# A change to a kernel

A Trainium2 kernel in Tile. Each change is traced through the code before it is run; then its result is given, and at the end why.

## The inputs

From the reference program:

~~~python
D_MODEL = 1024
BATCH = 1
SEQ = 2048
DEPTH = 1
HEAD_DIM = D_MODEL // 16
ATTN_HEADS = 6
ATTN_WIDTH = ATTN_HEADS * HEAD_DIM
ATTN_PATTERNS = ((128, 1), (512, 4), (2048, 16))
HEADS_PER_PATTERN = ATTN_HEADS // len(ATTN_PATTERNS)
CONV_GROUPS = 4
CONV_WIDTH = CONV_GROUPS * HEAD_DIM
CONV_TAPS = 31
LRU_HEADS = 6
LRU_WIDTH = LRU_HEADS * HEAD_DIM
LRU_CONV_TAPS = 4
LRU_C = 8.0
MIX_WIDTH = ATTN_WIDTH + CONV_WIDTH + LRU_WIDTH
D_FF = 4 * D_MODEL
RMS_EPS = 1e-6
LN_EPS = 1e-5
Q0 = 0
K0 = Q0 + ATTN_WIDTH
V0 = K0 + ATTN_WIDTH
CA0 = V0 + ATTN_WIDTH
CG0 = CA0 + CONV_WIDTH
LG0 = CG0 + CONV_WIDTH
LX0 = LG0 + LRU_WIDTH
IN_COLS = LX0 + LRU_WIDTH
kernel_name = "hymba_style_conv_dilattn_rglru_block"
_drawn_inputs = setup_inputs
def setup_inputs(seed: int = 0) -> dict:
    key = jax.random.key(seed)
    ks = jax.random.split(key, 20)
    n = jax.random.normal
    f32 = jnp.float32
    x = n(ks[0], (BATCH, SEQ, D_MODEL), f32)
    norm1_g = 1.0 + 0.02 * n(ks[1], (DEPTH, D_MODEL), f32)
    w_in = n(ks[2], (DEPTH, D_MODEL, IN_COLS), f32) * D_MODEL ** -0.5
    conv_dw_w = n(ks[3], (DEPTH, CONV_TAPS, CONV_WIDTH), f32) * CONV_TAPS ** -0.5
    conv_dw_b = 0.02 * n(ks[4], (DEPTH, CONV_WIDTH), f32)
    conv_ln_g = 1.0 + 0.02 * n(ks[5], (DEPTH, CONV_WIDTH), f32)
    conv_ln_b = 0.02 * n(ks[6], (DEPTH, CONV_WIDTH), f32)
    lru_conv_w = n(ks[7], (DEPTH, LRU_CONV_TAPS, LRU_WIDTH), f32) * LRU_CONV_TAPS ** -0.5
    lru_conv_b = 0.02 * n(ks[8], (DEPTH, LRU_WIDTH), f32)
    blk = LRU_WIDTH // LRU_HEADS
    lru_wa = n(ks[9], (DEPTH, LRU_HEADS, blk, blk), f32) * blk ** -0.5
    lru_ba = 0.02 * n(ks[10], (DEPTH, LRU_WIDTH), f32)
    lru_wx = n(ks[11], (DEPTH, LRU_HEADS, blk, blk), f32) * blk ** -0.5
    lru_bx = 0.02 * n(ks[12], (DEPTH, LRU_WIDTH), f32)
    a_c = jax.random.uniform(ks[13], (DEPTH, LRU_WIDTH), f32, 0.9, 0.999)
    a0 = a_c ** (1.0 / LRU_C)
    lru_lambda = jnp.log(a0) - jnp.log1p(-a0)
    w_out = n(ks[14], (DEPTH, MIX_WIDTH, D_MODEL), f32) * MIX_WIDTH ** -0.5
    norm2_g = 1.0 + 0.02 * n(ks[15], (DEPTH, D_MODEL), f32)
    w_up = n(ks[16], (DEPTH, D_MODEL, D_FF), f32) * D_MODEL ** -0.5
    w_down = n(ks[17], (DEPTH, D_FF, D_MODEL), f32) * D_FF ** -0.5
    final_g = 1.0 + 0.02 * n(ks[18], (D_MODEL,), f32)
    return {"x": x, "norm1_g": norm1_g, "w_in": w_in, "conv_dw_w": conv_dw_w, "conv_dw_b": conv_dw_b,
            "conv_ln_g": conv_ln_g, "conv_ln_b": conv_ln_b, "lru_conv_w": lru_conv_w, "lru_conv_b": lru_conv_b,
            "lru_wa": lru_wa, "lru_ba": lru_ba, "lru_wx": lru_wx, "lru_bx": lru_bx, "lru_lambda": lru_lambda,
            "w_out": w_out, "norm2_g": norm2_g, "w_up": w_up, "w_down": w_down, "final_g": final_g}
def setup_inputs(seed=0):
    import zlib
    import numpy as np
    out = dict(_drawn_inputs(seed))
    spreads = {}
    factors = {'norm1_g': 5.126,
     'conv_dw_b': 31.836,
     'conv_ln_g': 59.464,
     'conv_ln_b': 64.0,
     'lru_ba': 21.866,
     'lru_bx': 43.41,
     'norm2_g': 10.456,
     'final_g': 25.334,
     'lru_conv_b': 5.156}
    for name, (base, spread) in spreads.items():
        noise = np.random.default_rng([zlib.crc32(name.encode()), seed]).standard_normal(out[name].shape)
        drawn = base * np.exp(spread * noise) if base else spread * noise
        out[name] = __import__('jax').numpy.asarray(drawn.astype(out[name].dtype))
    for name, factor in factors.items():
        out[name] = (out[name] * factor).astype(out[name].dtype)
    return out
~~~

## The kernel

This version passes the check below.

~~~python
import numpy as np
import concourse.bass as bass
import concourse.tile as tile
from concourse import mybir
F32 = mybir.dt.float32
F32R = mybir.dt.float32r
AF = mybir.ActivationFunctionType
OP = mybir.AluOpType
PSUM = bass.MemoryType.PSUM
P = 128
D = 1024
S = 2048
HS = 1024
NB = 512
KT = D // P
F = 4096
HD = 64
CH = 4
TCKW = {"schedule_with_timeline_sim": False}
NCHUNK = F // P // CH
RMS_EPS = 1e-6
LN_EPS = 1e-5
TAPS = 31
LTAPS = 4
PATTERNS = ((128, 1), (512, 4), (2048, 16))
MASK = -1.0e30
LOW = -10_000_000
Q_T, K_T, V_T, CA_T, CG_T, LG_T, LX_T = 0, 3, 6, 9, 11, 13, 16
MIX_ORDER = [3, 4, 5, 6, 7, 0, 1, 2]
COLUMN_ORDER = [11, 9, 12, 10, 0, 3, 6, 1, 4, 7, 2, 5, 8, 16, 13, 17, 14, 18, 15]
VEC = {}
_n = 0
for _name, _w in (("norm1_g", KT), ("norm2_g", KT), ("final_g", KT), ("conv_dw_w", 2 * TAPS), ("conv_dw_b", 2),
                  ("conv_ln_g", 2), ("conv_ln_b", 2), ("lru_conv_w", 3 * LTAPS), ("lru_conv_b", 3),
                  ("lru_ba", 3), ("lru_bx", 3), ("lru_lambda", 3)):
    VEC[_name] = (_n, _w)
    _n += _w
VEC_N = _n
CONST_N = 6 * 256 + P
def shape_constants():
    c = np.zeros((P, CONST_N), np.float32)
    slopes = (2.0 ** (-8.0 * np.arange(1, 7) / 6)).astype(np.float32)
    i = np.arange(P)[:, None]
    j = np.arange(P)[None, :]
    for g, (window, dil) in enumerate(PATTERNS):
        if g < 2:
            prev, prev_ok = i + P - j, (i + P - j) <= window // dil
            own, own_ok = i - j, (i - j) >= 0
        else:
            same = (i // 64) == (j // 64)
            prev, prev_ok = 64 + (i % 64) - (j % 64), same
            own, own_ok = (i % 64) - (j % 64), same & ((i % 64) >= (j % 64))
        for h in range(2):
            s = slopes[2 * g + h]
            for n, (dist, ok) in enumerate(((prev, prev_ok), (own, own_ok))):
                bias = -s * (dil * dist).astype(np.float32)
                at = (2 * g + h) * 256 + n * P
                c[:, at:at + P] = np.where(ok, bias, np.float32(MASK))
    c[:, 6 * 256:] = np.eye(P, dtype=np.float32)
    return c
def body(tc, xt, w_in, w_out, w_up, w_down, vecs, lru_wa, lru_wx, consts, out):
    nc = tc.nc
    pools = []
    def pool(name, bufs, space=None):
        kw = {} if space is None else {"space": space}
        cm = tc.tile_pool(name=name, bufs=bufs, **kw)
        p = cm.__enter__()
        pools.append(cm)
        return p
    cst = pool("cst", 1)
    sp_ = pool("slots", 24)
    rp = pool("raw", 5)
    wp = pool("wsplit", 4)
    tp = pool("tmp", 3)
    rrp = pool("rows", 2)
    mp = pool("mix", 11)
    pm = pool("pmain", 4, PSUM)
    px = pool("pattn", 3, PSUM)
    pc = pool("pconv", 1, PSUM)
    head = pool("head", 1)
    def slot():
        return sp_.tile([P, HS], F32R, name="slot", tag="S")
    def acc_tile():
        return accp.tile([P, HS], F32, name="acc", tag="ACC")
    def z_tile():
        return head.tile([P, HS], F32, name="z", tag="Z", bufs=3)
    def wide_tile():
        return head.tile([P, HS + 32], F32, name="wide", tag="W", bufs=5)
    def work(h):
        return wide_tile() if h == 0 else mtile()
    def raw_tile():
        return rp.tile([P, NB], F32, name="raw", tag="RAW")
    def tmp_tile():
        return tp.tile([P, NB], F32, name="tmp", tag="T")
    def row_tile():
        return rrp.tile([P, HS], F32, name="row", tag="RR")
    def mtile():
        return mp.tile([P, 544], F32, name="m", tag="M")
    def main_bank():
        return pm.tile([P, NB], F32, name="mm", tag="mm")
    def mix_bank():
        return px.tile([P, NB], F32, name="mb", tag="mb")
    def conv_bank():
        return pc.tile([P, NB], F32, name="cb", tag="cb")
    def low():
        return tc.high_priority(offset=LOW)
    def first():
        return tc.high_priority()
    zscr = tc.dram_tile([9, P, S], F32, name="zscr")
    uscr = tc.dram_tile([2, P, S + 32], F32, name="uscr")
    lscr = tc.dram_tile([3, P, S + 32], F32, name="lscr")
    gscr = tc.dram_tile([3, P, S], F32, name="gscr")
    oscr = tc.dram_tile([3, P, S], F32, name="oscr")
    mscr = tc.dram_tile([8, P, S], F32, name="mscr")
    vec = cst.tile([P, VEC_N], F32, name="vec")
    nc.sync.dma_start(vec, vecs)
    con = cst.tile([P, CONST_N], F32, name="con")
    ident = con[:, 6 * 256:]
    ones_d = cst.tile([P, P], F32, name="ones_d")
    nc.gpsimd.memset(ones_d, 1.0 / D)
    ones_c = cst.tile([P, P], F32, name="ones_c")
    nc.gpsimd.memset(ones_c, 1.0 / 256)
    eps_r = cst.tile([P, 1], F32, name="eps_r")
    nc.gpsimd.memset(eps_r, RMS_EPS)
    eps_l = cst.tile([P, 1], F32, name="eps_l")
    nc.gpsimd.memset(eps_l, LN_EPS)
    wab = cst.tile([P, 6 * P], F32, name="wab")
    splus = cst.tile([P, 16], F32, name="splus")
    mcol = [cst.tile([P, 48], F32, name=f"mcol{h}") for h in range(2)]
    ncol = [cst.tile([P, 48], F32, name=f"ncol{h}") for h in range(2)]
    lcol = [cst.tile([P, 48], F32, name=f"lcol{h}") for h in range(2)]
    def v(name, i=0, n=1):
        at = VEC[name][0] + i
        return vec[:, at:at + n]
    def setup():
        nc.sync.dma_start(con, consts)
        nc.gpsimd.memset(wab, 0.0)
        for m, w in enumerate((lru_wa, lru_wx)):
            for t in range(3):
                for j in range(2):
                    at = (m * 3 + t) * P + j * HD
                    nc.sync.dma_start(wab[j * HD:(j + 1) * HD, at:at + HD], w[2 * t + j])
        zero = cst.tile([P, 32], F32, name="zero")
        nc.gpsimd.memset(zero, 0.0)
        for t in range(2):
            nc.sync.dma_start(uscr[t][:, 0:32], zero)
        for t in range(3):
            nc.sync.dma_start(lscr[t][:, 0:32], zero)
        lam = v("lru_lambda", 0, 3)
        w = [splus[:, 3 * i:3 * i + 3] for i in range(5)]
        nc.scalar.activation(w[0], lam, AF.Abs)
        nc.scalar.activation(w[0], w[0], AF.Exp, scale=-1.0)
        nc.vector.tensor_scalar(w[1], w[0], 2.0, None, op0=OP.add)
        nc.vector.reciprocal(w[1], w[1])
        nc.vector.tensor_tensor(w[0], w[0], w[1], OP.mult)
        nc.vector.tensor_tensor(w[1], w[0], w[0], OP.mult)
        nc.vector.memset(w[2], 1.0 / 19)
        for n in range(17, 0, -2):
            nc.vector.tensor_tensor(w[2], w[2], w[1], OP.mult)
            nc.vector.tensor_scalar(w[2], w[2], 1.0 / n, None, op0=OP.add)
        nc.vector.scalar_tensor_tensor(w[2], w[2], 2.0, w[0], op0=OP.mult, op1=OP.mult)
        nc.vector.tensor_scalar(w[3], lam, -1.0, 0.0, op0=OP.mult, op1=OP.max)
        nc.vector.tensor_add(w[2], w[2], w[3])
        nc.vector.tensor_scalar(w[3], w[2], 8.0, None, op0=OP.mult)
        nc.vector.tensor_scalar(w[4], w[2], -8.0, None, op0=OP.mult)
    def split(raw, h, l, scale=None):
        if scale is None:
            nc.scalar.copy(h, raw)
            nc.vector.tensor_sub(l, raw, h.bitcast(F32))
        else:
            nc.scalar.activation(h, raw, AF.Copy, scale=scale)
            nc.vector.scalar_tensor_tensor(l, raw, scale, h.bitcast(F32), op0=OP.mult, op1=OP.subtract)
    def load_w(src):
        raw = raw_tile()
        nc.sync.dma_start(raw, src)
        h = wp.tile([P, NB], F32R, name="wh", tag="WH")
        l = wp.tile([P, NB], F32R, name="wl", tag="WL")
        split(raw, h, l)
        return h, l
    def products(banks, w, n, a, first_, last_):
        wh, wl = w
        ah, al = a
        sl = slice(n * P, (n + 1) * P)
        for b, bank in enumerate(banks):
            cols = slice(b * NB, (b + 1) * NB)
            nc.tensor.matmul(bank, wh[:, sl], ah[:, cols], start=first_, stop=False)
        for b, bank in enumerate(banks):
            cols = slice(b * NB, (b + 1) * NB)
            nc.tensor.matmul(bank, wh[:, sl], al[:, cols], start=False, stop=False)
        for b, bank in enumerate(banks):
            cols = slice(b * NB, (b + 1) * NB)
            nc.tensor.matmul(bank, wl[:, sl], ah[:, cols], start=False, stop=last_)
    def sum_squares(sq, k, blk, src):
        cols = slice(blk * NB, (blk + 1) * NB)
        if k == 0:
            nc.scalar.activation(sq[:, cols], src, AF.Square)
        else:
            t = tmp_tile()
            nc.scalar.activation(t, src, AF.Square)
            nc.vector.tensor_add(sq[:, cols], sq[:, cols], t)
    def mean_bank(sq, blk):
        bank = main_bank()
        with first():
            nc.tensor.matmul(bank, ones_d, sq[:, blk * NB:(blk + 1) * NB], start=True, stop=True)
        return bank
    def groups(tiles, first_pair, last_pair):
        out_, i = [], 0
        n = len(tiles)
        if first_pair:
            out_.append(tiles[:2])
            i = 2
        stop = n - 2 if last_pair else n
        while i < stop:
            out_.append(tiles[i:i + 1])
            i += 1
        if last_pair:
            out_.append(tiles[stop:])
        return out_
    def project(src, group, acts, nk, evac):
        banks = [[main_bank() for _ in range(2)] for _ in group]
        w = {}
        for k in range(nk):
            for i, t in enumerate(group):
                if k % 4 == 0:
                    w[i] = load_w(src(t, k // 4))
                products(banks[i], w[i], k % 4, acts[k], k == 0, k == nk - 1)
        for i, t in enumerate(group):
            evac(t, banks[i])
    def inproj(h):
        acts = []
        sq = row_tile()
        for k in range(KT):
            hh, ll = slot(), slot()
            for blk in range(2):
                cols = slice(blk * NB, (blk + 1) * NB)
                raw = raw_tile()
                nc.sync.dma_start(raw, xt[k][:, h * HS + blk * NB:h * HS + (blk + 1) * NB])
                split(raw, hh[:, cols], ll[:, cols], v("norm1_g", k))
                sum_squares(sq, k, blk, raw)
            acts.append((hh, ll))
        r1 = row_tile()
        for blk in range(2):
            cols = slice(blk * NB, (blk + 1) * NB)
            bank = mean_bank(sq, blk)
            nc.scalar.activation(r1[:, cols], bank, AF.Sqrt, bias=eps_r)
            nc.vector.reciprocal(r1[:, cols], r1[:, cols])
        gates = {}
        tok = slice(h * HS, (h + 1) * HS)
        ptok = slice(32 + h * HS, 32 + (h + 1) * HS)
        def evac(t, banks):
            z = z_tile()
            for b, bank in enumerate(banks):
                cols = slice(b * NB, (b + 1) * NB)
                r = r1[:, cols]
                zc = z[:, cols]
                if t < CA_T:
                    g = t % 3
                    src = bank
                    if g == 1:
                        zc = zc.rearrange("p (r s) -> p s r", r=4)
                        src = bank.rearrange("p (s r) -> p s r", r=4)
                        r = r.rearrange("p (s r) -> p s r", r=4)
                    elif g == 2:
                        zc = z.rearrange("p (r s) -> p s r", r=16)[:, b * 32:(b + 1) * 32, :]
                        src = bank.rearrange("p (s r) -> p s r", r=16)
                        r = r.rearrange("p (s r) -> p s r", r=16)
                    if t < K_T:
                        nc.vector.scalar_tensor_tensor(zc, src, HD ** -0.5, r, op0=OP.mult, op1=OP.mult)
                    else:
                        nc.vector.tensor_mul(zc, src, r)
                else:
                    nc.vector.tensor_mul(zc, bank, r)
                    if CA_T <= t < CG_T:
                        nc.vector.tensor_mul(zc, zc, gates[t - CA_T][:, cols])
            if t < CA_T:
                nc.sync.dma_start(zscr[t][:, tok], z)
            elif t < CG_T:
                nc.sync.dma_start(uscr[t - CA_T][:, ptok], z)
            elif t < LG_T:
                nc.scalar.activation(z, z, AF.Sigmoid)
                gates[t - CG_T] = z
            elif t < LX_T:
                nc.scalar.activation(z, z, AF.Gelu_apprx_tanh)
                nc.sync.dma_start(gscr[t - LG_T][:, tok], z)
            else:
                nc.sync.dma_start(lscr[t - LX_T][:, ptok], z)
        for grp in groups(COLUMN_ORDER, h == 0, True):
            project(lambda t, q: w_in[t][:, q * NB:(q + 1) * NB], grp, acts, KT, evac)
    def conv_mixer(h):
        n = HS if h == 0 else NB
        for t0 in range(h * HS, (h + 1) * HS, n):
            ys = []
            for t in range(2):
                u = work(h)
                nc.sync.dma_start(u[:, :n + 30], uscr[t][:, t0 + 2:t0 + n + 32])
                a = work(h)[:, :n]
                nc.vector.tensor_scalar(a, u[:, 0:n], v("conv_dw_w", t * TAPS), v("conv_dw_b", t), op0=OP.mult, op1=OP.add)
                for k in range(1, TAPS):
                    nc.vector.scalar_tensor_tensor(a, u[:, k:k + n], v("conv_dw_w", t * TAPS + k), a, op0=OP.mult, op1=OP.add)
                ys.append(a)
            for c in range(0, n, NB):
                yc = [a[:, c:c + NB] for a in ys]
                s = mtile()[:, :NB]
                nc.vector.tensor_add(s, yc[0], yc[1])
                bank = conv_bank()
                with first():
                    nc.tensor.matmul(bank, ones_c, s, start=True, stop=True)
                for a in yc:
                    nc.vector.tensor_sub(a, a, bank)
                q0 = mtile()[:, :NB]
                nc.scalar.activation(s, yc[0], AF.Square)
                nc.scalar.activation(q0, yc[1], AF.Square)
                nc.vector.tensor_add(q0, q0, s)
                bank = conv_bank()
                with first():
                    nc.tensor.matmul(bank, ones_c, q0, start=True, stop=True)
                nc.scalar.activation(s, bank, AF.Sqrt, bias=eps_l)
                nc.vector.reciprocal(s, s)
                for t, a in enumerate(yc):
                    nc.vector.tensor_mul(a, a, s)
                    nc.scalar.activation(a, a, AF.Silu, scale=v("conv_ln_g", t), bias=v("conv_ln_b", t))
                    nc.sync.dma_start(mscr[3 + t][:, t0 + c:t0 + c + NB], a)
    state = cst.tile([P, 3], F32, name="state")
    def lru_mixer(h):
        n = HS if h == 0 else NB
        for t0 in range(h * HS, (h + 1) * HS, n):
            for t in range(3):
                x = work(h)
                nc.sync.dma_start(x[:, :n + 3], lscr[t][:, t0 + 29:t0 + n + 32])
                gg = work(h)[:, :n]
                nc.sync.dma_start(gg, gscr[t][:, t0:t0 + n])
                u = work(h)[:, :n]
                nc.vector.tensor_scalar(u, x[:, 0:n], v("lru_conv_w", t * LTAPS), v("lru_conv_b", t), op0=OP.mult, op1=OP.add)
                for k in range(1, LTAPS):
                    nc.vector.scalar_tensor_tensor(u, x[:, k:k + n], v("lru_conv_w", t * LTAPS + k), u, op0=OP.mult, op1=OP.add)
                r, i = work(h)[:, :n], work(h)[:, :n]
                for m, (dst, name) in enumerate(((r, "lru_ba"), (i, "lru_bx"))):
                    for c in range(0, n, NB):
                        bank = conv_bank()
                        with first():
                            nc.tensor.matmul(bank, wab[:, (m * 3 + t) * P:(m * 3 + t + 1) * P], u[:, c:c + NB], start=True, stop=True)
                        nc.scalar.activation(dst[:, c:c + NB], bank, AF.Sigmoid, bias=v(name, t))
                nc.vector.tensor_mul(u, u, i)
                a = work(h)[:, :n]
                nc.scalar.activation(a, r, AF.Exp, scale=splus[:, 12 + t:13 + t])
                nc.scalar.activation(r, r, AF.Tanh, scale=splus[:, 9 + t:10 + t])
                nc.scalar.activation(i, a, AF.Square)
                nc.vector.scalar_tensor_tensor(r, i, 1.0, r, op0=OP.add, op1=OP.mult)
                nc.scalar.activation(r, r, AF.Sqrt)
                nc.vector.tensor_mul(u, u, r)
                init = 0.0 if t0 == 0 else state[:, t:t + 1]
                nc.vector.tensor_tensor_scan(i, a, u, init, OP.mult, OP.add)
                if t0 + n < S:
                    nc.vector.tensor_copy(state[:, t:t + 1], i[:, n - 1:n])
                nc.vector.tensor_mul(gg, gg, i)
                nc.sync.dma_start(mscr[5 + t][:, t0:t0 + n], gg)
    def attn_batch(h, g, bt):
        c0 = h * HS + bt * NB
        q = mtile()[:, :NB]
        nc.sync.dma_start(q, zscr[Q_T + g][:, c0:c0 + NB])
        k = mtile()[:, :NB]
        nc.sync.dma_start(k, zscr[K_T + g][:, c0:c0 + NB])
        vv = mtile()[:, :NB]
        nc.sync.dma_start(vv, zscr[V_T + g][:, c0:c0 + NB])
        back = (P, NB, HS)[g]
        lead = 1 if g == 0 else 4
        has_prev = c0 - back >= 0
        kp = vp = None
        if has_prev:
            kp = mtile()[:, :lead * P]
            nc.sync.dma_start(kp, zscr[K_T + g][:, c0 - back:c0 - back + lead * P])
            vp = mtile()[:, :lead * P]
            nc.sync.dma_start(vp, zscr[V_T + g][:, c0 - back:c0 - back + lead * P])
        def to_tokens(src, n):
            bank = mix_bank()
            with first():
                for u in range(n):
                    nc.tensor.transpose(bank[:, u * P:(u + 1) * P], src[:, u * P:(u + 1) * P], ident)
            dst = mtile()[:, :n * P]
            nc.scalar.copy(dst, bank[:, :n * P])
            return dst
        vt = to_tokens(vv, 4)
        vpt = to_tokens(vp, lead) if has_prev else None
        ob = mix_bank()
        for u in range(4):
            sl = slice(u * P, (u + 1) * P)
            if g == 0:
                prev = (k, vt, slice((u - 1) * P, u * P)) if u else ((kp, vpt, slice(0, P)) if has_prev else None)
            else:
                prev = (kp, vpt, sl) if has_prev else None
            col = (g * 8 + bt * 4 + u) * 2
            s = mix_bank()
            sb = mtile()[:, :NB]
            for j in range(2):
                hp = slice(j * HD, (j + 1) * HD)
                lo = 0 if prev else P
                with first():
                    if prev:
                        nc.tensor.matmul(s[:, j * 256:j * 256 + P], q[hp, sl], prev[0][hp, prev[2]], start=True, stop=True)
                    nc.tensor.matmul(s[:, j * 256 + P:j * 256 + 256], q[hp, sl], k[hp, sl], start=True, stop=True)
                at = (2 * g + j) * 256
                nc.vector.tensor_tensor_reduce(
                    sb[:, j * 256 + lo:j * 256 + 256], s[:, j * 256 + lo:j * 256 + 256], con[:, at + lo:at + 256],
                    1.0, -3.0e38, OP.add, OP.max, mcol[h][:, col + j:col + j + 1])
            nc.vector.tensor_scalar(ncol[h][:, col:col + 2], mcol[h][:, col:col + 2], -1.0, None, op0=OP.mult)
            for j in range(2):
                lo = 0 if prev else P
                pj = sb[:, j * 256 + lo:j * 256 + 256]
                nc.scalar.activation(pj, pj, AF.Exp, bias=ncol[h][:, col + j:col + j + 1],
                                     accum_out=lcol[h][:, col + j:col + j + 1])
            pt = mix_bank()
            with first():
                for n in range(4):
                    if n % 2 or prev:
                        nc.tensor.transpose(pt[:, n * P:(n + 1) * P], sb[:, n * P:(n + 1) * P], ident)
            ps = mtile()[:, :NB]
            if prev:
                nc.scalar.copy(ps, pt)
            else:
                for j in range(2):
                    nc.scalar.copy(ps[:, j * 256 + P:j * 256 + 256], pt[:, j * 256 + P:j * 256 + 256])
            for j in range(2):
                hp = slice(j * HD, (j + 1) * HD)
                with first():
                    if prev:
                        pc = slice(prev[2].start + j * HD, prev[2].start + (j + 1) * HD)
                        nc.tensor.matmul(ob[hp, sl], prev[1][:, pc], ps[:, j * 256:j * 256 + P], start=True, stop=False)
                    oc = slice(u * P + j * HD, u * P + (j + 1) * HD)
                    nc.tensor.matmul(ob[hp, sl], vt[:, oc], ps[:, j * 256 + P:j * 256 + 256], start=not prev, stop=True)
        return ob
    def attn_pattern(h, g):
        t0 = h * HS
        if g < 2:
            for bt in range(2):
                ob = attn_batch(h, g, bt)
                o = mtile()[:, :NB]
                if g == 0:
                    nc.scalar.copy(o, ob)
                else:
                    nc.scalar.copy(o.rearrange("p (s r) -> p r s", r=4), ob.rearrange("p (r s) -> p r s", r=4))
                nc.sync.dma_start(oscr[g][:, t0 + bt * NB:t0 + (bt + 1) * NB], o)
        else:
            o = [mtile()[:, :NB] for _ in range(2)]
            for bt in range(2):
                ob = attn_batch(h, g, bt).rearrange("p (r s) -> p r s", r=8)
                for b in range(2):
                    dst = o[b].rearrange("p (s r) -> p r s", r=16)[:, bt * 8:(bt + 1) * 8, :]
                    nc.scalar.copy(dst, ob[:, :, b * 32:(b + 1) * 32])
            for b in range(2):
                nc.sync.dma_start(oscr[g][:, t0 + b * NB:t0 + (b + 1) * NB], o[b])
    def rows_bank(cols, g, bt):
        bank = mix_bank()
        c = (g * 8 + bt * 4) * 2
        wide = mtile()[:, :NB]
        nc.scalar.copy(wide.rearrange("p (c w) -> p c w", w=HD), cols[:, c:c + 8].unsqueeze(2).to_broadcast([P, 8, HD]))
        with first():
            for u in range(4):
                nc.tensor.transpose(bank[:, u * P:(u + 1) * P], wide[:, u * P:(u + 1) * P], ident)
        return bank
    def natural(tiles, g, bt):
        if g == 0:
            return [(tiles[bt], slice(0, NB), None)]
        if g == 1:
            return [(tiles[bt].rearrange("p (s r) -> p r s", r=4), None, None)]
        return [(tiles[b].rearrange("p (s r) -> p r s", r=16)[:, bt * 8:(bt + 1) * 8, :], None, b) for b in range(2)]
    def unit_view(bank, g, b):
        if g == 0:
            return bank
        if g == 1:
            return bank.rearrange("p (r s) -> p r s", r=4)
        return bank.rearrange("p (r s) -> p r s", r=8)[:, :, b * 32:(b + 1) * 32]
    def combine(h):
        ms = []
        for g in range(3):
            tiles = [mtile()[:, :NB] for _ in range(2)]
            for bt in range(2):
                bank = rows_bank(mcol[h], g, bt)
                for dst, _, b in natural(tiles, g, bt):
                    nc.scalar.copy(dst, unit_view(bank, g, b))
            ms.append(tiles)
        top = [mtile()[:, :NB] for _ in range(2)]
        for b in range(2):
            nc.vector.tensor_max(top[b], ms[0][b], ms[1][b])
            nc.vector.tensor_max(top[b], top[b], ms[2][b])
            for g in range(3):
                nc.vector.tensor_sub(ms[g][b], ms[g][b], top[b])
                nc.scalar.activation(ms[g][b], ms[g][b], AF.Exp)
        for g in range(3):
            part = [mtile()[:, :NB] for _ in range(2)] if g == 2 else None
            for bt in range(2):
                bank = rows_bank(lcol[h], g, bt)
                if g == 1:
                    part = {bt: mtile()[:, :NB]}
                dsts = natural(top if g == 0 else part, g, bt)
                for (dst, _, b), (e, _, _) in zip(dsts, natural(ms[g], g, bt)):
                    nc.vector.tensor_mul(dst, unit_view(bank, g, b), e)
                if g == 1:
                    nc.vector.tensor_add(top[bt], top[bt], part[bt])
            if g == 2:
                for b in range(2):
                    nc.vector.tensor_add(top[b], top[b], part[b])
        for b in range(2):
            nc.vector.reciprocal(top[b], top[b])
            t0 = h * HS + b * NB
            for g in range(3):
                o = mtile()[:, :NB]
                nc.sync.dma_start(o, oscr[g][:, t0:t0 + NB])
                nc.vector.tensor_mul(ms[g][b], ms[g][b], top[b])
                nc.vector.tensor_mul(o, o, ms[g][b])
                nc.sync.dma_start(mscr[g][:, t0:t0 + NB], o)
    def mixers(h):
        with low():
            conv_mixer(h)
            for g in range(3):
                attn_pattern(h, g)
            lru_mixer(h)
            combine(h)
    def outproj(h):
        acts = []
        for k in MIX_ORDER:
            hh, ll = slot(), slot()
            for blk in range(2):
                cols = slice(blk * NB, (blk + 1) * NB)
                raw = raw_tile()
                nc.sync.dma_start(raw, mscr[k][:, h * HS + blk * NB:h * HS + (blk + 1) * NB])
                split(raw, hh[:, cols], ll[:, cols])
            acts.append((hh, ll))
        sq = row_tile()
        x1 = [None] * KT
        order = []
        def evac(d, banks):
            x1[d] = acc_tile()
            for b, bank in enumerate(banks):
                cols = slice(b * NB, (b + 1) * NB)
                raw = raw_tile()
                nc.sync.dma_start(raw, xt[d][:, h * HS + b * NB:h * HS + (b + 1) * NB])
                nc.vector.tensor_add(x1[d][:, cols], bank, raw)
                sum_squares(sq, len(order), b, x1[d][:, cols])
            order.append(d)
        xs = [None] * KT
        def split_x1(d):
            hh, ll = slot(), slot()
            for b in range(2):
                cols = slice(b * NB, (b + 1) * NB)
                split(x1[d][:, cols], hh[:, cols], ll[:, cols], v("norm2_g", d))
            xs[d] = (hh, ll)
        for grp in groups(list(range(KT)), False, True):
            project(lambda t, q: w_out[t][:, q * NB:(q + 1) * NB], grp, acts, KT, evac)
            if grp[-1] < 4:
                split_x1(grp[-1])
        for d in range(4, KT):
            split_x1(d)
        ms = row_tile()
        for b in range(2):
            cols = slice(b * NB, (b + 1) * NB)
            bank = mean_bank(sq, b)
            nc.scalar.activation(ms[:, cols], bank, AF.Identity, bias=eps_r)
        for d in range(KT):
            for b in range(2):
                cols = slice(b * NB, (b + 1) * NB)
                nc.vector.tensor_mul(x1[d][:, cols], x1[d][:, cols], ms[:, cols])
        return x1, xs, ms
    def mlp(h, x1, xs, ms):
        for c in range(NCHUNK):
            ffs = []
            def evac_up(t, banks):
                hh, ll = slot(), slot()
                for b, bank in enumerate(banks):
                    cols = slice(b * NB, (b + 1) * NB)
                    r = tmp_tile()
                    nc.scalar.activation(r, bank, AF.Relu)
                    nc.vector.tensor_mul(r, r, r)
                    split(r, hh[:, cols], ll[:, cols])
                ffs.append((hh, ll))
            for i in range(CH):
                project(lambda t, q: w_up[t][:, q * NB:(q + 1) * NB], [c * CH + i], xs, KT, evac_up)
            def evac_down(d, banks):
                for b, bank in enumerate(banks):
                    cols = slice(b * NB, (b + 1) * NB)
                    nc.vector.tensor_add(x1[d][:, cols], x1[d][:, cols], bank)
            for d in range(KT):
                project(lambda t, q: w_down[c][t], [d], ffs, CH, evac_down)
        for b in range(2):
            nc.vector.reciprocal(ms[:, b * NB:(b + 1) * NB], ms[:, b * NB:(b + 1) * NB])
        sq = row_tile()
        for b in range(2):
            cols = slice(b * NB, (b + 1) * NB)
            for d in range(KT):
                nc.vector.tensor_mul(x1[d][:, cols], x1[d][:, cols], ms[:, cols])
                sum_squares(sq, d, b, x1[d][:, cols])
            bank = mean_bank(sq, b)
            nc.scalar.activation(sq[:, cols], bank, AF.Sqrt, bias=eps_r)
            nc.vector.reciprocal(sq[:, cols], sq[:, cols])
            for d in range(KT):
                nc.vector.scalar_tensor_tensor(x1[d][:, cols], x1[d][:, cols], v("final_g", d), sq[:, cols], op0=OP.mult, op1=OP.mult)
                nc.sync.dma_start(out[d][:, h * HS + b * NB:h * HS + (b + 1) * NB], x1[d][:, cols])
    inproj(0)
    setup()
    mixers(0)
    inproj(1)
    pools.pop().__exit__(None, None, None)
    accp = pool("acc", 8)
    mixers(1)
    for h in range(2):
        mlp(h, *outproj(h))
    for cm in reversed(pools):
        cm.__exit__(None, None, None)
_LAUNCH = (("xt", (KT, P, S)), ("w_in", (19, P, KT * P)), ("w_out", (KT, P, KT * P)), ("w_up", (F // P, P, KT * P)),
           ("w_down", (NCHUNK, KT, P, CH * P)), ("vecs", (P, VEC_N)), ("lru_wa", (6, HD, HD)), ("lru_wx", (6, HD, HD)),
           ("consts", (P, CONST_N)))
def kernel(**inputs):
    import concourse.bacc as bacc
    from concourse.bass_utils import run_bass_kernel_spmd
    a = {k: np.asarray(x) for k, x in inputs.items()}
    def lhs(w, m):
        return w.reshape(KT, P, m, P).transpose(2, 1, 0, 3).reshape(m, P, KT * P)
    def chan(x):
        return x.reshape(-1, x.shape[-1] // P, P).transpose(2, 1, 0).reshape(P, -1)
    arrays = {
        "xt": a["x"][0].T.reshape(KT, P, S),
        "w_in": lhs(a["w_in"][0], 19),
        "w_out": lhs(a["w_out"][0].reshape(KT, P, D)[MIX_ORDER].reshape(D, D), KT),
        "w_up": lhs(a["w_up"][0], F // P),
        "w_down": a["w_down"][0].reshape(NCHUNK, CH, P, KT, P).transpose(0, 3, 2, 1, 4).reshape(NCHUNK, KT, P, CH * P),
        "vecs": np.concatenate([chan(a[n] if n == "final_g" else a[n][0]) for n in VEC], axis=1),
        "lru_wa": a["lru_wa"][0],
        "lru_wx": a["lru_wx"][0],
        "consts": shape_constants(),
    }
    arrays = {f"in_{k}": np.ascontiguousarray(x) for k, x in arrays.items()}
    nc = bacc.Bacc("TRN2", target_bir_lowering=False, num_devices=1)
    args = [nc.dram_tensor(f"in_{n}", shape, F32, kind="ExternalInput").ap() for n, shape in _LAUNCH]
    out = nc.dram_tensor("out", (KT, P, S), F32, kind="ExternalOutput").ap()
    with tile.TileContext(nc, **TCKW) as tc:
        body(tc, *args, out)
    r = run_bass_kernel_spmd(nc, [arrays], core_ids=[0])
    got = r.results[0]["out"]
    return np.ascontiguousarray(got.reshape(D, S).T).reshape(1, S, D)
~~~

## The check

Each version is built for the chip and then run in the instruction-level simulator with its race detector on. The run must end, and the outputs must be finite and agree with the reference within bounds. A version can fail by a data race, a semaphore race, a deadlock, NaN or inf, wrong values, a read of memory that it has not written, or a refusal by the build. The simulator fills memory that was never written with NaN and refuses most reads of bytes that still belong to an earlier tile. Tile gives a tile its slot at its first write; tiles of one tag take their slots in the order in which the code first writes them, while other ready work may be reordered; a deadlock over slots is found when the kernel is built. The race detector takes semaphore waits and drains, with what follows from them, as order. Queue order serves between TensorE's matmuls and transposes, except in the row-tile case below; on another engine it does not order a compute instruction's write after an earlier compute instruction's read, whatever the distance. It also counts as data races, when nothing orders them, two engines on one PSUM bank and 32-partition quadrant, reads included; two matmuls from different row tiles of one tiling mode into one bank and quadrant; and two Pool instructions in which different Q7 cores both read or both write the same 16 partitions, the cores being counted from each operand's start partition. A wait on an engine's compute instruction covers its earlier compute instructions. Most reads of SBUF or PSUM bytes last written under another tensor's name are refused, padding included.

## Change 1, to the kernel above

~~~diff
--- before.py
+++ after.py
@@ -111,6 +111,8 @@
     lscr = tc.dram_tile([3, P, S + 32], F32, name="lscr")
     gscr = tc.dram_tile([3, P, S], F32, name="gscr")
     oscr = tc.dram_tile([3, P, S], F32, name="oscr")
+    rscr = tc.dram_tile([3, 4, S], F32, name="rscr")
+    wscr = tc.dram_tile([3, 2, S], F32, name="wscr")
     mscr = tc.dram_tile([8, P, S], F32, name="mscr")
     vec = cst.tile([P, VEC_N], F32, name="vec")
     nc.sync.dma_start(vec, vecs)
@@ -126,9 +128,8 @@
     nc.gpsimd.memset(eps_l, LN_EPS)
     wab = cst.tile([P, 6 * P], F32, name="wab")
     splus = cst.tile([P, 16], F32, name="splus")
-    mcol = [cst.tile([P, 48], F32, name=f"mcol{h}") for h in range(2)]
+    stat = [cst.tile([P, 96], F32, name=f"stat{h}") for h in range(2)]
     ncol = [cst.tile([P, 48], F32, name=f"ncol{h}") for h in range(2)]
-    lcol = [cst.tile([P, 48], F32, name=f"lcol{h}") for h in range(2)]
     def v(name, i=0, n=1):
         at = VEC[name][0] + i
         return vec[:, at:at + n]
@@ -220,6 +221,8 @@
         banks = [[main_bank() for _ in range(2)] for _ in group]
         w = {}
         for k in range(nk):
+            if k == len(acts):
+                acts.more()
             for i, t in enumerate(group):
                 if k % 4 == 0:
                     w[i] = load_w(src(t, k // 4))
@@ -227,24 +230,34 @@
         for i, t in enumerate(group):
             evac(t, banks[i])
     def inproj(h):
-        acts = []
         sq = row_tile()
-        for k in range(KT):
-            hh, ll = slot(), slot()
+        class Acts(list):
+            def more(self):
+                k = len(self)
+                hh, ll = slot(), slot()
+                for blk in range(2):
+                    cols = slice(blk * NB, (blk + 1) * NB)
+                    raw = raw_tile()
+                    nc.sync.dma_start(raw, xt[k][:, h * HS + blk * NB:h * HS + (blk + 1) * NB])
+                    split(raw, hh[:, cols], ll[:, cols], v("norm1_g", k))
+                    sum_squares(sq, k, blk, raw)
+                self.append((hh, ll))
+        acts = Acts()
+        if h:
+            while len(acts) < KT:
+                acts.more()
+        cols_ = groups(COLUMN_ORDER, h == 0, True)
+        r1 = row_tile()
+        def norm():
             for blk in range(2):
                 cols = slice(blk * NB, (blk + 1) * NB)
-                raw = raw_tile()
-                nc.sync.dma_start(raw, xt[k][:, h * HS + blk * NB:h * HS + (blk + 1) * NB])
-                split(raw, hh[:, cols], ll[:, cols], v("norm1_g", k))
-                sum_squares(sq, k, blk, raw)
-            acts.append((hh, ll))
-        r1 = row_tile()
-        for blk in range(2):
-            cols = slice(blk * NB, (blk + 1) * NB)
-            bank = mean_bank(sq, blk)
-            nc.scalar.activation(r1[:, cols], bank, AF.Sqrt, bias=eps_r)
-            nc.vector.reciprocal(r1[:, cols], r1[:, cols])
+                bank = mean_bank(sq, blk)
+                nc.scalar.activation(r1[:, cols], bank, AF.Sqrt, bias=eps_r)
+                nc.vector.reciprocal(r1[:, cols], r1[:, cols])
+        if h:
+            norm()
         gates = {}
+        held = []
         tok = slice(h * HS, (h + 1) * HS)
         ptok = slice(32 + h * HS, 32 + (h + 1) * HS)
         def evac(t, banks):
@@ -284,8 +297,13 @@
                 nc.sync.dma_start(gscr[t - LG_T][:, tok], z)
             else:
                 nc.sync.dma_start(lscr[t - LX_T][:, ptok], z)
-        for grp in groups(COLUMN_ORDER, h == 0, True):
-            project(lambda t, q: w_in[t][:, q * NB:(q + 1) * NB], grp, acts, KT, evac)
+        for grp in cols_:
+            ready = len(acts) == KT
+            project(lambda t, q: w_in[t][:, q * NB:(q + 1) * NB], grp, acts, KT, evac if ready else lambda t, b_: held.append((t, b_)))
+            if not ready:
+                norm()
+                for t, b_ in held:
+                    evac(t, b_)
     def conv_mixer(h):
         n = HS if h == 0 else NB
         for t0 in range(h * HS, (h + 1) * HS, n):
@@ -388,7 +406,10 @@
                 prev = (k, vt, slice((u - 1) * P, u * P)) if u else ((kp, vpt, slice(0, P)) if has_prev else None)
             else:
                 prev = (kp, vpt, sl) if has_prev else None
-            col = (g * 8 + bt * 4 + u) * 2
+            unit = g * 8 + bt * 4 + u
+            top = stat[h][:, 4 * unit:4 * unit + 2]
+            tot = stat[h][:, 4 * unit + 2:4 * unit + 4]
+            neg = ncol[h][:, 2 * unit:2 * unit + 2]
             s = mix_bank()
             sb = mtile()[:, :NB]
             for j in range(2):
@@ -401,13 +422,12 @@
                 at = (2 * g + j) * 256
                 nc.vector.tensor_tensor_reduce(
                     sb[:, j * 256 + lo:j * 256 + 256], s[:, j * 256 + lo:j * 256 + 256], con[:, at + lo:at + 256],
-                    1.0, -3.0e38, OP.add, OP.max, mcol[h][:, col + j:col + j + 1])
-            nc.vector.tensor_scalar(ncol[h][:, col:col + 2], mcol[h][:, col:col + 2], -1.0, None, op0=OP.mult)
+                    1.0, -3.0e38, OP.add, OP.max, top[:, j:j + 1])
+            nc.vector.tensor_scalar(neg, top, -1.0, None, op0=OP.mult)
             for j in range(2):
                 lo = 0 if prev else P
                 pj = sb[:, j * 256 + lo:j * 256 + 256]
-                nc.scalar.activation(pj, pj, AF.Exp, bias=ncol[h][:, col + j:col + j + 1],
-                                     accum_out=lcol[h][:, col + j:col + j + 1])
+                nc.scalar.activation(pj, pj, AF.Exp, bias=neg[:, j:j + 1], accum_out=tot[:, j:j + 1])
             pt = mix_bank()
             with first():
                 for n in range(4):
@@ -448,66 +468,61 @@
                     nc.scalar.copy(dst, ob[:, :, b * 32:(b + 1) * 32])
             for b in range(2):
                 nc.sync.dma_start(oscr[g][:, t0 + b * NB:t0 + (b + 1) * NB], o[b])
-    def rows_bank(cols, g, bt):
+    def stat_rows(h, g, b):
         bank = mix_bank()
-        c = (g * 8 + bt * 4) * 2
-        wide = mtile()[:, :NB]
-        nc.scalar.copy(wide.rearrange("p (c w) -> p c w", w=HD), cols[:, c:c + 8].unsqueeze(2).to_broadcast([P, 8, HD]))
         with first():
-            for u in range(4):
-                nc.tensor.transpose(bank[:, u * P:(u + 1) * P], wide[:, u * P:(u + 1) * P], ident)
-        return bank
-    def natural(tiles, g, bt):
-        if g == 0:
-            return [(tiles[bt], slice(0, NB), None)]
-        if g == 1:
-            return [(tiles[bt].rearrange("p (s r) -> p r s", r=4), None, None)]
-        return [(tiles[b].rearrange("p (s r) -> p r s", r=16)[:, bt * 8:(bt + 1) * 8, :], None, b) for b in range(2)]
-    def unit_view(bank, g, b):
-        if g == 0:
-            return bank
-        if g == 1:
-            return bank.rearrange("p (r s) -> p r s", r=4)
-        return bank.rearrange("p (r s) -> p r s", r=8)[:, :, b * 32:(b + 1) * 32]
+            if g < 2:
+                for u in range(4):
+                    unit = g * 8 + b * 4 + u
+                    dst = bank[0:4, u * P:(u + 1) * P] if g == 0 else bank[0:4, u:NB:4]
+                    nc.tensor.transpose(dst, stat[h][:, 4 * unit:4 * unit + 4], ident)
+            else:
+                eye = ident.rearrange("p (j s) -> p j s", j=2)[:, :, b * 32:(b + 1) * 32]
+                rows = bank[0:4, :].rearrange("p (s r) -> p r s", r=16)
+                for u in range(8):
+                    unit = 16 + u
+                    nc.tensor.matmul(rows[:, 2 * u:2 * u + 2, :], stat[h][:, 4 * unit:4 * unit + 4], eye, start=True, stop=True)
+        row = mtile()
+        nc.scalar.copy(row[0:4, :NB], bank[0:4, :])
+        nc.sync.dma_start(rscr[g][:, h * HS + b * NB:h * HS + (b + 1) * NB], row[0:4, :NB])
     def combine(h):
-        ms = []
+        t0 = h * HS
         for g in range(3):
-            tiles = [mtile()[:, :NB] for _ in range(2)]
-            for bt in range(2):
-                bank = rows_bank(mcol[h], g, bt)
-                for dst, _, b in natural(tiles, g, bt):
-                    nc.scalar.copy(dst, unit_view(bank, g, b))
-            ms.append(tiles)
-        top = [mtile()[:, :NB] for _ in range(2)]
+            for b in range(2):
+                stat_rows(h, g, b)
+        ml = mtile()
+        m = ml[:, 0:48].rearrange("p (g w) -> p g w", g=3)
+        l = ml[:, 48:96].rearrange("p (g w) -> p g w", g=3)
+        top, tot = ml[:, 96:112], ml[:, 112:128]
+        for g in range(3):
+            for dst, k in ((m, 0), (l, 2)):
+                for j in range(2):
+                    nc.sync.dma_start(dst[j * HD:(j + 1) * HD, g, :],
+                                      rscr[g][k + j, t0:t0 + HS].rearrange("(c w) -> c w", w=16))
+        def wide(a):
+            return a.unsqueeze(1).to_broadcast([P, 3, 16])
+        nc.vector.tensor_max(top, m[:, 0, :], m[:, 1, :])
+        nc.vector.tensor_max(top, top, m[:, 2, :])
+        nc.vector.tensor_tensor(m, m, wide(top), OP.subtract)
+        nc.scalar.activation(m, m, AF.Exp)
+        nc.vector.tensor_tensor(l, l, m, OP.mult)
+        nc.vector.tensor_add(tot, l[:, 0, :], l[:, 1, :])
+        nc.vector.tensor_add(tot, tot, l[:, 2, :])
+        nc.vector.reciprocal(tot, tot)
+        nc.vector.tensor_tensor(m, m, wide(tot), OP.mult)
+        for g in range(3):
+            for j in range(2):
+                nc.sync.dma_start(wscr[g][j, t0:t0 + HS].rearrange("(c w) -> c w", w=16), m[j * HD:(j + 1) * HD, g, :])
         for b in range(2):
-            nc.vector.tensor_max(top[b], ms[0][b], ms[1][b])
-            nc.vector.tensor_max(top[b], top[b], ms[2][b])
+            c = slice(t0 + b * NB, t0 + (b + 1) * NB)
             for g in range(3):
-                nc.vector.tensor_sub(ms[g][b], ms[g][b], top[b])
-                nc.scalar.activation(ms[g][b], ms[g][b], AF.Exp)
-        for g in range(3):
-            part = [mtile()[:, :NB] for _ in range(2)] if g == 2 else None
-            for bt in range(2):
-                bank = rows_bank(lcol[h], g, bt)
-                if g == 1:
-                    part = {bt: mtile()[:, :NB]}
-                dsts = natural(top if g == 0 else part, g, bt)
-                for (dst, _, b), (e, _, _) in zip(dsts, natural(ms[g], g, bt)):
-                    nc.vector.tensor_mul(dst, unit_view(bank, g, b), e)
-                if g == 1:
-                    nc.vector.tensor_add(top[bt], top[bt], part[bt])
-            if g == 2:
-                for b in range(2):
-                    nc.vector.tensor_add(top[b], top[b], part[b])
-        for b in range(2):
-            nc.vector.reciprocal(top[b], top[b])
-            t0 = h * HS + b * NB
-            for g in range(3):
+                w = mtile()[:, :NB]
+                for j in range(2):
+                    nc.sync.dma_start(w[j * HD:(j + 1) * HD, :], wscr[g][j:j + 1, c].to_broadcast([HD, NB]))
                 o = mtile()[:, :NB]
-                nc.sync.dma_start(o, oscr[g][:, t0:t0 + NB])
-                nc.vector.tensor_mul(ms[g][b], ms[g][b], top[b])
-                nc.vector.tensor_mul(o, o, ms[g][b])
-                nc.sync.dma_start(mscr[g][:, t0:t0 + NB], o)
+                nc.sync.dma_start(o, oscr[g][:, c])
+                nc.vector.tensor_mul(o, o, w)
+                nc.sync.dma_start(mscr[g][:, c], o)
     def mixers(h):
         with low():
             conv_mixer(h)
~~~

### Trace

1. Hunks in order.
 - DRAM tiles `rscr` [3,4,S] and `wscr` [3,2,S] are added.
 - `mcol` and `lcol` are replaced by `stat` [P,96] per half; `ncol` stays.
 - `project` gains `if k == len(acts): acts.more()`.
 - `inproj` gets a list subclass `Acts`, a function `norm()`, a list `held`, and an evacuation that is deferred while the activations are incomplete. This touches tags S, RAW, RR, T, Z and PSUM tag mm.
 - `attn_batch` now indexes `stat[h]` by `unit`.
 - `rows_bank`, `natural` and `unit_view` go; `stat_rows` comes (tag mb, tag M, `rscr`).
 - `combine` is rewritten with `ml`, `wscr` and broadcast loads.

2. `project` with plain lists. Does `acts.more()` ever run on a list that has no such method? In `outproj`, `acts` has 8 entries and `nk` is 8, so k runs 0..7 and never equals 8. In `mlp`, `xs` has 8 entries with `nk` 8, and `ffs` has 4 entries with `nk` `CH` = 4, all appended before the down projection. The condition is false in each, so this closes.

3. `Acts` for h = 1. The loop `while len(acts) < KT` fills 8 entries (16 slots of the 24 under tag S) and then `norm()` runs before any `project`. At that point the program order of tag mm is the same as before the change: two mean banks, then the group's banks. `ready` is true for every group and `evac` is passed directly. Nothing differs there in substance.

4. `Acts` for h = 0, first group. `groups(COLUMN_ORDER, True, True)` gives first `[11, 9]`, then singles, then the last pair. `project` runs `banks = [[main_bank() for _ in range(2)] for _ in group]`, which is 2 × 2 = 4 tiles of tag mm. First trip, k = 0: `len(acts)` is 0, so `more()` loads block 0 and writes `sq`; `products` for t = 11 then t = 9 write all four tiles with `start=True`. Middle trip, k = 4: `len(acts)` is 4, `more()` runs, and both weight pieces are reloaded by `load_w`. Weight tiles under WH and WL number two live of 4 buffers, which suffices. Last trip, k = 7: the eighth `more()` runs, and the products carry `stop=True`. The four banks now hold finished sums.

5. What happens to those four banks? `ready` was computed as `len(acts) == KT` before `project`, when `len(acts)` was 0, so it is False. The evacuation passed is `lambda t, b_: held.append((t, b_))`, which issues no instruction. No reader of the four tiles has been traced when `project` returns.

6. Then `norm()` runs, before the loop `for t, b_ in held: evac(t, b_)`. For blk = 0 it calls `mean_bank(sq, blk)`, whose body is unchanged: `bank = main_bank()` followed by `nc.tensor.matmul(bank, ones_d, sq[...], start=True, stop=True)`. That is a fifth tile of tag mm. The pool is `pm = pool("pmain", 4, PSUM)`, and the diff does not touch that line. Each tile is [128, 512] fp32, one 2 KiB bank, so tag mm has exactly 4 slots. The fifth tile must take the slot of one of the four project tiles once that tile's last reader has finished.

7. Who is the last reader? For t = 11, `evac` takes the branch `nc.vector.tensor_mul(zc, bank, r)` with `r = r1[:, cols]`. For t = 9 it takes the same branch and then multiplies by `gates[0]`. Every reader of the four banks therefore needs `r1`. `r1` is written only in `norm()`, by `nc.scalar.activation(r1[:, cols], bank, AF.Sqrt, bias=eps_r)` on the mean bank and then `reciprocal`. The chain for block 0: evacuation of bank (11, 0) needs `r1[:, 0:512]`; that needs the mean matmul; that needs a mm slot; that needs a project bank released; that needs an evacuation. The chain is a cycle.

8. Could another order break the cycle? Could the mean matmul take a slot before the project banks do, given `with first()`? Tiles of one tag are first written in code order, and the four project tiles are first written at k = 0, before the mean tile. Moreover `sq` is complete only after the eighth `sum_squares`, in `more()` at k = 7. The priority cannot bypass that. Could a different PSUM pool serve it? `mix_bank` uses `pattn` and `conv_bank` uses `pconv`, but `main_bank` returns only tag mm. Nor does physical space help: the three pools sum to 4 + 3 + 1 = 8 banks, and the Trainium skill's PSUM page gives 8 banks per partition, so all are assigned. In the former code the two mean banks came before the group, and their reader, the Sqrt, freed them without any evacuation.

9. The remaining places, to see whether something is refused while tracing, before slots are assigned. `stat[h][:, 4*unit:4*unit+4]`: the last unit is 23, ending at column 96, within [P,96]. `top` and `tot` split these as maxima at 0..1 and sums at 2..3, both written before use; `neg` reaches column 48 of `ncol`. In `stat_rows`, the transpose of [128,4] fp32 with `ident` as 128×128 gives [4,128] in `bank[0:4, ...]`; for g = 1 the output is `bank[0:4, u:NB:4]`, 128 columns. For g = 2, `eye` is [P,2,32] and `rows[:, 2u:2u+2, :]` is [4,2,32], matching 64 elements; u = 7 covers rows 14..15. Eight units × 64 columns fill 512. Operand shapes agree.

10. `combine`: `rscr[g][k + j, t0:t0+HS]` viewed as (64,16) loads into `dst[j*64:(j+1)*64, g, :]`, which is [64,16]; j = 0,1 fills 128 partitions and k = 0 or 2 picks maxima or sums. Columns of `ml` reach 128 of 544. `wide(a)` broadcasts [P,16] to [P,3,16], matching `m`. `wscr` is written for both j before its broadcast load into `w[j*64:(j+1)*64, :]`, [64,512]. Each `rscr` row is written by both b before being read. DMA involves SBUF and DRAM only. No shape or engine objection appears.

11. Weighing. The later hunks look consistent in their arithmetic. The first-group path of `inproj(0)` asks for a fifth live tile of a four-slot tag while the four holders wait on its result. This does not depend on timing or data, and slot allocation settles it as the kernel is built, before any value is computed. The forecast is a deadlock over PSUM slots in tag mm, found at build.

Verdict before the run: it deadlocks (chance of passing: 3 in 100).

### Result

The version deadlocked.

~~~text
DeadlockException: Deadlock detected!
Tile mm_366 (needed by I-367, InstMatmult from kernel.py::205) is waiting for a slot of tag 'mm' (without tag= or offset=, a tile's tag is its name) of pool 'pmain' (bufs=4); all of that tag's slots are held by mm_118, mm_119, mm_120, mm_121.
Tile wh_522 (needed by I-524, InstTensorCopy from kernel.py::169) is waiting for a slot of tag 'WH' of pool 'wsplit' (bufs=4); all of that tag's slots are held by wh_388, wh_418, wh_454, wh_484.
Tile raw_682 (needed by I-683, InstDMACopy from kernel.py::176) is waiting for a slot of tag 'RAW' of pool 'raw' (bufs=5); all of that tag's slots are held by raw_520, raw_550, raw_586, raw_616, raw_652.
If the tiles on a line above must be live at the same time, raise bufs= for their tag or give some of them another tag.
  line 649, in kernel: with tile.TileContext(nc, **TCKW) as tc:
~~~

## Trying a fix

Steps 6 and 7 found this fault: `mm_366` is the mean matmul's fifth tile, and `mm_118` to `mm_121` are the four held project banks. A repair must give the first half's mean a bank outside tag `mm`; tag `mb` has three, idle there.

~~~diff
--- before.py
+++ after.py
@@ -200,6 +200,6 @@
             nc.scalar.activation(t, src, AF.Square)
             nc.vector.tensor_add(sq[:, cols], sq[:, cols], t)
-    def mean_bank(sq, blk):
-        bank = main_bank()
+    def mean_bank(sq, blk, make=main_bank):
+        bank = make()
         with first():
             nc.tensor.matmul(bank, ones_d, sq[:, blk * NB:(blk + 1) * NB], start=True, stop=True)
@@ -252,5 +252,5 @@
             for blk in range(2):
                 cols = slice(blk * NB, (blk + 1) * NB)
-                bank = mean_bank(sq, blk)
+                bank = mean_bank(sq, blk, main_bank if h else mix_bank)
                 nc.scalar.activation(r1[:, cols], bank, AF.Sqrt, bias=eps_r)
                 nc.vector.reciprocal(r1[:, cols], r1[:, cols])
~~~

Both mean matmuls of `inproj(0)` take `mb` slots, which attention writes only later in code order. Then `r1` is ready, the deferred evacuations run and the four `mm` banks are released; the waits on `WH` and `RAW` should clear with them. PSUM stays at eight banks. The remaining risk is the rewritten statistics path, whose values and races the deadlock hid; its row order and head halves agree on recounting. Chance of passing: 88 in 100.

The patched version passed the check.

The run confirms that moving the first half's mean matmuls to tag `mb` removes the deadlock; nothing was run on a chip. The patch cures the fault: the cycle over slots is gone, and the interleaved loading and the compact statistics stay. It gives up only exclusive use of the attention banks, at a point before attention needs them. `conv_bank()` would be another place: its one slot is freed by each Sqrt. Two phrases above the patch need correcting. `mm_366` is the first mean tile, the fifth tile of tag `mm`, and a bank outside that tag is one repair, not one that a repair must use: a first group of one column tile would hold two `mm` slots and leave two for the means.

## Why change 1 failed

The deciding rule is that a tile waits until a slot of its tag is released; it comes from the message, and the cycle comes from the code.

On a chip. The build stops while the instructions are being ordered, so no program exists and nothing reaches a chip.

The trace in hindsight. The forecast was right, and by the real cause. Steps 4 to 7 decided it and hold, and step 8 rightly closed the escape through priority. Two counts there are to be read per block: at `k = 0` `more()` loads both blocks, where step 4 names only block 0, and the eighth `sum_squares` of step 8 is the eighth of each block, since `more()` calls it twice, sixteen times in all. Neither touches the cycle.

The pass of the patched version, which leaves the later hunks as they were, settles for this check the operands and data paths of `stat_rows` and `combine`, which steps 9 and 10 examined for shape and order of writes. No step rested on left-out lines.

To carry over. When a change defers the last use of tiles, in PSUM or in SBUF, until a value is ready, count the slots of their tag and check that, with those tiles held, enough slots are left for every tile of that tag that computing the value needs.
